# A change to a kernel

A Trainium2 kernel in raw Bass. Each change is traced through the code before it is run; then its result is given, and at the end why.

## The inputs

From the reference program:

~~~python
D_MODEL = 2048
BATCH = 1
SEQ = 1024
DEPTH = 1
CHUNK = 64
N_MEM = 256
EPS = 1e-6
ROPE_THETA = 10000.0
A_HEADS = 16
A_KV_HEADS = 2
A_GROUP = A_HEADS // A_KV_HEADS
A_HEAD_DIM = 64
A_WINDOW = 128
A_WIN_CHUNKS = A_WINDOW // CHUNK
A_WIDTH = A_HEADS * A_HEAD_DIM
B_HEADS = 4
B_NOPE = 128
B_ROPE = 64
B_V = 128
B_Q_RANK = 512
B_KV_RANK = 256
B_WIDTH = B_HEADS * B_V
Q_BLOCK = 128
M_HEADS = 4
M_HEAD_DIM = 128
M_WIDTH = M_HEADS * M_HEAD_DIM
MIX_WIDTH = A_WIDTH + B_WIDTH + M_WIDTH
IN_SPLITS = (A_WIDTH, A_KV_HEADS * A_HEAD_DIM, A_KV_HEADS * A_HEAD_DIM, A_WIDTH,
             B_Q_RANK, B_KV_RANK, B_ROPE, B_WIDTH,
             M_WIDTH, M_WIDTH)
IN_WIDTH = sum(IN_SPLITS)
kernel_name = 'hybrid_swa_mla_memxattn_gated_layer'
_drawn_inputs = setup_inputs
def setup_inputs(seed: int = 0) -> dict:
    key = jax.random.key(seed)
    ks = jax.random.split(key, 24)
    def nrm(k, shape, scale):
        return jax.random.normal(k, shape, dtype=jnp.float32) * scale
    def gain(k, shape):
        return 1.0 + 0.02 * jax.random.normal(k, shape, dtype=jnp.float32)
    x = nrm(ks[0], (BATCH, SEQ, D_MODEL), 1.0)
    mem = nrm(ks[1], (BATCH, N_MEM, D_MODEL), 1.0)
    offset = jax.random.randint(ks[2], (BATCH, 1), 0, 16, dtype=jnp.int32) * CHUNK
    positions = (offset + jnp.arange(SEQ, dtype=jnp.int32)[None, :]).astype(jnp.int32)
    return {
        'x': x,
        'mem': mem,
        'positions': positions,
        'g_in': gain(ks[3], (DEPTH, D_MODEL)),
        'w_in': nrm(ks[4], (DEPTH, D_MODEL, IN_WIDTH), D_MODEL ** -0.5),
        'a_g_q': gain(ks[5], (DEPTH, A_HEAD_DIM)),
        'a_g_k': gain(ks[6], (DEPTH, A_HEAD_DIM)),
        'a_sinks': nrm(ks[7], (DEPTH, A_HEADS), 0.5),
        'b_g_cq': gain(ks[8], (DEPTH, B_Q_RANK)),
        'b_w_q_up': nrm(ks[9], (DEPTH, B_Q_RANK, B_HEADS * (B_NOPE + B_ROPE)), B_Q_RANK ** -0.5),
        'b_g_ckv': gain(ks[10], (DEPTH, B_KV_RANK)),
        'b_w_kv_up': nrm(ks[11], (DEPTH, B_KV_RANK, B_HEADS * (B_NOPE + B_V)), B_KV_RANK ** -0.5),
        'b_g_q_nope': gain(ks[12], (DEPTH, B_NOPE)),
        'b_g_q_rope': gain(ks[13], (DEPTH, B_ROPE)),
        'b_g_k_nope': gain(ks[14], (DEPTH, B_NOPE)),
        'b_g_k_rope': gain(ks[15], (DEPTH, B_ROPE)),
        'm_g_mem': gain(ks[16], (DEPTH, D_MODEL)),
        'm_w_kv': nrm(ks[17], (DEPTH, D_MODEL, 2 * M_WIDTH), D_MODEL ** -0.5),
        'm_g_q': gain(ks[18], (DEPTH, M_HEAD_DIM)),
        'm_g_k': gain(ks[19], (DEPTH, M_HEAD_DIM)),
        'w_o': nrm(ks[20], (DEPTH, MIX_WIDTH, D_MODEL), MIX_WIDTH ** -0.5),
    }
def setup_inputs(seed=0):
    import zlib
    import numpy as np
    out = dict(_drawn_inputs(seed))
    spreads = {}
    factors = {'g_in': 8.0,
     'a_g_q': 8.0,
     'a_g_k': 8.0,
     'a_sinks': 8.0,
     'b_g_cq': 8.0,
     'b_g_ckv': 8.0,
     'b_g_q_nope': 8.0,
     'b_g_q_rope': 8.0,
     'b_g_k_nope': 8.0,
     'b_g_k_rope': 8.0,
     'm_g_mem': 8.0,
     'm_g_q': 8.0,
     'm_g_k': 8.0}
    for name, (base, spread) in spreads.items():
        noise = np.random.default_rng([zlib.crc32(name.encode()), seed]).standard_normal(out[name].shape)
        drawn = base * np.exp(spread * noise) if base else spread * noise
        out[name] = __import__('jax').numpy.asarray(drawn.astype(out[name].dtype))
    for name, factor in factors.items():
        out[name] = (out[name] * factor).astype(out[name].dtype)
    return out
~~~

## The kernel

This version passes the check below. Parts that the changes do not touch are left out, as marked.

~~~python
from contextlib import ExitStack
import concourse.bass as bass
import numpy as np
from concourse import mybir
F32 = mybir.dt.float32
F32R = mybir.dt.float32r
I32 = mybir.dt.int32
ALU = mybir.AluOpType
ACT = mybir.ActivationFunctionType
X = mybir.AxisListType.X
P = 128
D = 2048
SEQ = 1024
KT = D // P
# ... lines 15 to 21 left out
BH, BN, BR, BV = 4, 128, 64, 128
# ... lines 23 to 29 left out
TWO_PI = 2 * float(np.pi)
# ... lines 31 to 33 left out
_C2 = float(np.round((TWO_PI - _C1) * 2.0 ** 20) / 2.0 ** 20)
# ... lines 35 to 37 left out
CPG = KT // 2
CH_KR = NGROUP * CPG
CH_GATE = CH_KR + 2
NGV = 6
CH_MEM = CH_GATE + NGV * CPG
CH_OUT = CH_MEM + 2 * CPG
NCH = CH_OUT - NGV * CPG
NG = 4
GORDER = ((4, 5, 6, 0, 1, 2, 3, 7),) + (tuple(range(CPG)),) * (NGV - 1)
BUILDS = (("sums", 0), ("sums", 1), ("sums", 2), ("turn", 0), ("turn", 1), ("turn", 2), ("sums", 3), ("turn", 3))
NPAIR = KT // 2
OPV = NPAIR // 2
NCOL = D // (2 * P)
NVISIT = 2 * NCOL
NOUT = NVISIT * OPV
ZRING, HRING = 3, 2
# ... lines 54 to 59 stand in the diff
    if isinstance(value, int) and value <= 0:
        return
    e.wait_ge(sem, value)
class Steps:
    def __init__(self, engine, sem):
        self.engine, self.sem, self.n = engine, sem, 0
    def did(self, ins):
        ins.then_inc(self.sem, 1)
        self.n = self.n + 1
    def settle(self):
        self.engine.wait_ge(self.sem, self.n)
def pipelined(engine, n, body, steps=(), tail=2):
    before = [s.n for s in steps]
# ... lines 73 to 78 left out
    for last in range(n - tail, n):
        for s, b, k in zip(steps, before, per):
            s.n = b + last * k
        body(last)
def below(c, n):
    return c < n if isinstance(c, int) else True
def layer(nc, io):
    with ExitStack() as ctx:
# ... lines 87 to 100 left out
        def small(name, shape, dt=F32):
            size = int(np.prod(shape[1:])) * 4
            return at(name, shape, dt, region((size + 31) // 32 * 32))
        def inside(start, size):
            where = [start]
            def place(name, shape, dt=F32):
                t = at(name, shape, dt, where[0])
                where[0] += int(np.prod(shape[1:])) * 4
# ... lines 109 to 130 left out
        S = at("S", [P, 8, HALF], F32, RS)
# ... lines 132 to 153 left out
        ends = np.cumsum([n for _, n in row_names])
# ... lines 155 to 163 left out
        stack = small("stack", [P, BR])
# ... lines 165 to 174 left out
        nothing = small("nothing", [P, 1])
# ... lines 176 to 241 left out
        left_first = [at(f"left_first{u}", [P, 4, HALF], F32R, left_at[u][0]) for u in range(NPAIR)]
        left_second = [at(f"left_second{u}", [P, 3, HALF], F32R, left_at[u][1]) for u in range(NPAIR)]
        left_sum = [at(f"left_sum{u}", [P, 3, HALF], F32, left_at[u][2]) if u != 6 else None for u in range(NPAIR)]
        left_sumlo = [at(f"left_sumlo{u}", [P, 3, HALF], F32R, left_at[u][2]) if u != 6 else None for u in range(NPAIR)]
# ... lines 246 to 251 left out
        z = [at(f"z{i}", [P, 7, P], F32, z_at[i]) for i in range(ZRING)]
        z_lo = [at(f"z_lo{i}", [P, 7, P], F32R, z_at[i]) for i in range(ZRING)]
        zh_at = (R0 + 61440, RT + 8192)
        z_hi = [at(f"z_hi{i}", [P, 7, P], F32R, zh_at[i]) for i in range(HRING)]
        xq = at("xq", [P, 4, HALF], F32, small_at + 7680)
        part_a = at("part_a", [P, HALF], F32, small_at + 15872)
        part_b = at("part_b", [P, HALF], F32, small_at + 17920)
        assert small_at + 19968 <= nc.sbuf_usable_end
        ps = ctx.enter_context(nc.psum_tensor("ps", [P, 8, HALF], F32))
        def scratch(name, shape):
            return nc.dram_tensor(name, shape, F32, kind="Internal").ap()
# ... lines 263 to 272 left out
        w_loaded = [sem(f"w_loaded{i}") for i in range(RAW)]
        hi_ready, lo_ready, w_used = sem("hi_ready"), sem("lo_ready"), sem("w_used")
# ... lines 275 to 290 left out
        summed, p1_kept, drained = sem("summed"), sem("p1_kept"), sem("drained")
# ... lines 292 to 319 left out
        o_summed, o_drained = sem("o_summed"), sem("o_drained")
        x_added = sem("x_added")
        xq_moved = [sem(f"xq_moved{i}") for i in range(4)]
# ... lines 323 to 327 left out
        MEM_BANKS = ((P7, P6), (P3, P4))
        WARM = 19
        G_FREE = {P6: 1, P5: 2, P7: 3, P2: 4, P3: 5, P4: 6, PLAIN: 7}
# ... lines 331 to 343 left out
            return 8 + 4 * v + q
        def gate_stores(q, v):
            return 16 * (2 + v)
        def z_landed(c):
            return 16 * (len(range(c % ZRING, CH_OUT, RAW)) + c // ZRING + 1)
        def xq_in(visit):
# ... lines 350 to 359 stand in the diff
        def qr_steps(t):
            return t + min(t, SPLIT_TILES)
        @block.sync
        def _(sp):
            def load_w(n, slot, first=False, src=None):
                if not first:
                    sp.wait_ge(hi_ready, n - (RAW - 1))
                    sp.wait_ge(lo_ready, n - (RAW - 1))
                sp.dma_start(w_raw[:, slot, :], io["w"][n if src is None else src]).then_inc(w_loaded[slot], 16)
            def load_late(n):
                if n - RAW < CH_GATE:
                    sp.wait_ge(hi_ready, n - (RAW - 1))
                    sp.wait_ge(lo_ready, n - (RAW - 1))
                else:
                    sp.wait_ge(w_used, n - (RAW - 1))
                if is_gate(n):
                    v, i = gate_unit(n)
                    sp.dma_start(w_raw[:, n % RAW, 0:HALF], io["w_gate"][v * CPG + GORDER[v][i]]
                                 ).then_inc(w_loaded[n % RAW], 16)
                else:
                    sp.dma_start(w_raw[:, n % RAW, :], io["w"][n - NGV * CPG]).then_inc(w_loaded[n % RAW], 16)
            def load_x(k2):
                sp.dma_start(x_raw[:, 2 * k2:2 * k2 + 2, :],
                             io["xT"][2 * k2:2 * k2 + 2].rearrange("k p s -> p k s")).then_inc(x_loaded[k2], 16)
            sp.dma_start(w_raw[:, 0, 0:HALF], io["w"][0, :, 0:HALF]).then_inc(w0_loaded, 16)
            for half in range(2):
                tok = slice(half * HALF, (half + 1) * HALF)
                sp.dma_start(x_raw[:, 0, tok], io["xT"][0, :, tok]).then_inc(x0_loaded[half], 16)
            sp.dma_start(w_raw[:, 0, HALF:], io["w"][0, :, HALF:]).then_inc(w_loaded[0], 16)
            sp.dma_start(x_raw[:, 1, :], io["xT"][1]).then_inc(x_loaded[0], 16)
# ... lines 390 to 409 left out
            for n in range(CH_MEM + RAW, CH_OUT):
                load_w(n, n % RAW, src=n - NGV * CPG)
            sp.wait_ge(w_used, CH_MEM)
# ... lines 413 to 417 left out
            sp.wait_ge(w_used, CH_OUT)
# ... lines 419 to 445 left out
                sp.dma_start(c_q[:, par, :], mq_s[bass.ds(t * P, P), :]).then_inc(M.q_loaded[par], 16)
            sp.wait_ge(A.turned, NCHUNK)
            for t in range(6):
                load_mq(t, t % 2)
            sp.wait_ge(B.p_turned, len(BSTEPS))
            def load_z(c):
# ... lines 452 to 467 stand in the diff
            for t in range(6, TT):
                load_mq(t, t % 2)
# ... lines 470 to 482 stand in the diff
        def _(pool):
            steps = Steps(pool, pool_sem)
            g = nc.gpsimd
            steps.did(g.memset(ident[:], 0.0))
            steps.settle()
            g.affine_select(out=ident[:], in_=ident[:], compare_op=ALU.not_equal, fill=1.0, base=0,
# ... lines 489 to 491 left out
            pool.dma_start(row_gains[:], io["rows"].to_broadcast([P, row_gains.shape[-1]])).then_inc(consts_loaded, 16)
            pool.dma_start(late_gains[:], io["late"].to_broadcast([P, late_gains.shape[-1]])).then_inc(consts_loaded, 16)
            pool.dma_start(posi[:], io["positions"]).then_inc(consts_loaded, 16)
            for o in range(2):
                pool.dma_start(sinks[64 * o:64 * o + 64, :], io["sinks"][o:o + 1, :].to_broadcast([64, AJ])
# ... lines 497 to 505 left out
            for t in range(TT):
                wait(pool, nat_summed, t - 3)
                pool.dma_start(x_nat[:, t % 4, :], io["x"][t * P:(t + 1) * P, :]).then_inc(pool_loaded[t % 4], 16)
            pool.wait_ge(nat_summed, TT)
            steps.did(g.tensor_scalar(rs_col[:], rs_col[:], 1.0 / D, EPS, ALU.mult, ALU.add))
# ... lines 511 to 531 left out
            for v in range(NGV - 1):
                store_visit(v)
            last = CH_MEM - CPG
            pool.wait_ge(w_used, last + 2)
            for q in range(4):
                pool.dma_start(mem_raw[:, 4 * q:4 * q + 4, :], io["memT"][4 * q:4 * q + 4].rearrange("k p s -> p k s")
                               ).then_inc(pool_loaded[q], 16)
            pool.wait_ge(w_used, last + 4)
            pool.dma_start(m_nat[:], io["mem"].rearrange("t p n -> p t n")).then_inc(mem_nat_loaded, 16)
            pool.wait_ge(w_used, last + 5)
            pool.dma_start(uq_raw[:], io["w_q_up"].rearrange("k p n -> p k n")).then_inc(uq_loaded, 16)
            pool.wait_ge(w_used, last + 7)
            pool.dma_start(ukv_raw[:], io["w_kv_up"].rearrange("k p n -> p k n")).then_inc(ukv_loaded, 16)
            def last_times(q):
                i = gate_block(NGV - 1, q)
                pool.wait_ge(g_sig_ready, i + 1)
                g.tensor_tensor(gy[:, q, :], gy[:, q, :], g_sig[:, i % 2, :], ALU.mult).then_inc(g_done, 1)
                store_gate(i, q, 2 + 2 * NGV + q % 2, q // 2)
            root(8)
            pool.wait_ge(m_summed, 2)
            steps.did(g.tensor_scalar(ms_col[:], ms_col[:], 1.0 / D, EPS, ALU.mult, ALU.add))
# ... lines 553 to 564 left out
            for q in range(4):
                pool.wait_ge(g_stored[q], gate_stores(q, NGV))
# ... lines 567 to 577 left out
                wait(pool, M.gates_loaded, 16 * i)
                pool.wait_ge(B.gated, 3 * TT + 2 * i)
                tok = slice(2 * i * P, 2 * (i + 1) * P)
                pool.dma_start(mixed[:, AJ + BH + 2:KT, tok], gate_s[AJ + BH + 2:KT, :, tok].rearrange("j p s -> p j s")
                               ).then_inc(M.gates_loaded, 16)
            pool.wait_ge(B.p_turned, len(BSTEPS))
# ... lines 584 to 595 stand in the diff
        def _(act):
            a = nc.scalar
            act.dma_start(cols[:], io["cols"]).then_inc(g_loaded, 16)
            def high(n):
                if is_gate(n) and gate_pair(n) < NG:
                    act.wait_ge(z_made, gate_blocks_to(n))
                else:
                    act.wait_ge(w_loaded[n % RAW], 16 * (n // RAW + 1))
                if n >= CH_MEM:
                    act.wait_ge(w_used, n - 2)
                    a.activation(mw_hi[(n - CH_MEM) % 3][:], w_raw[:, n % RAW, :], ACT.Copy).then_inc(hi_ready, 1)
                    return
                wait(act, w_used, n - SPLIT + 1)
# ... lines 609 to 619 left out
            for c in range(CPG):
# ... lines 621 to 625 left out
                for k in X_TILES[c]:
                    if k == 0:
# ... lines 628 to 631 left out
                        act.wait_ge(w_loaded[0], 16)
# ... lines 633 to 639 left out
            def evacuate(group):
# ... lines 641 to 643 left out
                for t in range(TT):
                    if t < TT - 1:
                        act.wait_ge(acc_done, (TT - 1) * group + t + 1)
                    else:
                        act.wait_ge(w_used, CPG * (group + 1))
# ... lines 649 to 660 left out
            def sums_high(u):
                act.wait_ge(g_sums, BUILDS.index(("sums", u)) + 1)
# ... lines 663 to 668 left out
            def turn_high(u):
                act.wait_ge(g_sums, BUILDS.index(("turn", u)) + 1)
# ... lines 671 to 675 left out
            def keep_first(v):
                act.wait_ge(summed, 7 * v + 1)
                act.wait_ge(g_stored[0], gate_stores(0, v))
                a.activation(gy[:, 0, :], ps[:, P1, :], ACT.Copy).then_inc(p1_kept, 1)
# ... lines 680 to 698 left out
            act.wait_ge(w_used, CH_KR + 2)
            a.activation(kr_a[:], ps[:, 0:2, :].rearrange("p a n -> p (a n)"), ACT.Copy).then_inc(kr_raw, 1)
            for n in range(CH_GATE, CH_MEM):
# ... lines 702 to 713 left out
                if i == GORDER[v].index(NG - 1) + 1:
                    keep_first(v)
                if v == NGV - 1 and i >= 4:
                    memory_high(i - 4)
                if v == NGV - 1 and i == 6:
# ... lines 719 to 729 left out
            for c in range(1, CPG):
# ... lines 731 to 734 left out
                if c >= 6:
                    gate_sigmoid(gate_block(NGV - 1, c - 6))
# ... lines 737 to 749 left out
            for m in range(2):
# ... lines 751 to 754 left out
                for t in range(2):
                    act.wait_ge(mem_done, m + 1) if t == 0 else act.wait_ge(w_used, CH_MEM + CPG * (m + 1))
# ... lines 757 to 859 left out
            for step in range(TT):
                if step >= 1:
                    up_in(step)
                if step >= 2:
                    up_square(step - 2)
                if step >= 1:
                    up_out(step - 1)
                if step >= 3:
                    up_keep(step - 3)
                if step in (4, 5):
                    gate_sigmoid(gate_block(NGV - 1, step - 2))
# ... lines 871 to 884 left out
            def left_high(u, part):
                act.wait_ge(sums_made, u + 1)
                if part == 1 and u == 6:
                    for i in range(3):
                        ins = a.activation(left_second[u][:, i, :], left_s[u][i], ACT.Copy)
                    ins.then_inc(left_hi_made, 1)
                    return
                src, dst = (mixed[:, 2 * u:2 * u + 2, :], left_first[u][:]) if part == 0 else (left_sum[u][:], left_second[u][:])
                a.activation(flat(dst), flat(src), ACT.Copy).then_inc(left_hi_made, 1)
            def z_high(c):
                act.wait_ge(z_made, gate_blocks_to(CH_MEM - 1) + c + 1)
                act.wait_ge(w_used, CH_OUT + c - HRING + 1)
                a.activation(flat(z_hi[c % HRING][:]), flat(z[c % ZRING][:]), ACT.Copy).then_inc(hi_ready, 1)
# ... lines 898 to 904 left out
            for s in range(len(BSTEPS)):
# ... lines 906 to 915 left out
                if s in (14, 15):
                    left_high(0, s - 14)
                if s in (29, 30):
                    left_high(1, s - 29)
            def ahead(c):
                if c == 2:
                    act.wait_ge(B.pv, len(BSTEPS))
                if c in (2, 3):
                    left_high(2, c - 2)
                if c in (4, 5):
                    z_high(c - 4)
                if c in (6, 7):
                    left_high(3, c - 6)
# ... lines 929 to 932 left out
            for c in range(NOUT):
                visit = c // OPV
                if 2 <= c + 1 < NOUT:
                    z_high(c + 1)
                if c % OPV == OPV - 1:
                    act.wait_ge(o_summed, 6 * visit + 1)
                    wait(act, x_added, visit)
                    a.activation(part_a[:], ps[:, out_bank(visit, P1), :], ACT.Copy).then_inc(p1_kept, 1)
# ... lines 941 to 950 stand in the diff
            steps = Steps(dve, dve_sem)
            def do(ins):
                steps.did(ins)
                steps.settle()
            def low(n):
                dve.wait_ge(hi_ready, n + 1)
                if is_gate(n):
                    wide = gate_width(n)
                    v.tensor_tensor(w_rlo[:, n % RAW, 0:wide], w_raw[:, n % RAW, 0:wide],
                                    w_hi[:, n % SPLIT, 0:wide].bitcast(F32), ALU.subtract).then_inc(lo_ready, 1)
                    return
                if n >= CH_MEM:
                    v.tensor_tensor(mw_lo[(n - CH_MEM) % 3][:], w_raw[:, n % RAW, :],
                                    mw_hi[(n - CH_MEM) % 3][:].bitcast(F32), ALU.subtract).then_inc(lo_ready, 1)
                    return
                wait(dve, w_used, n - SPLIT + 1)
                v.tensor_tensor(w_lo[:, n % SPLIT, :], w_raw[:, n % RAW, :], w_hi[:, n % SPLIT, :].bitcast(F32),
                                ALU.subtract).then_inc(lo_ready, 1)
            dve.wait_ge(g_loaded, 16)
            for c in range(CPG):
# ... lines 971 to 976 left out
                for k in X_TILES[c]:
                    if k == 0:
# ... lines 979 to 985 left out
                        v.tensor_tensor(w_lo[:, 0, HALF:], w_raw[:, 0, HALF:], w_hi[:, 0, HALF:].bitcast(F32),
                                        ALU.subtract).then_inc(lo_ready, 1)
# ... lines 988 to 992 left out
            def angles():
# ... lines 994 to 1000 left out
                do(v.tensor_scalar(turns, turns, ROUND, None, ALU.add))
# ... lines 1002 to 1005 left out
                do(v.tensor_scalar(cos[:], sin[:], TWO_PI / 4, None, ALU.add))
# ... lines 1007 to 1010 left out
            def tables(gain):
                lo, hi = gain[:, 0:32], gain[:, 32:64]
                for k, (f, part) in enumerate(((cos, lo), (sin, hi), (cos, hi), (sin, lo))):
                    steps.did(v.tensor_tensor(tab[:, k], f[:], part.unsqueeze(1).to_broadcast([P, TT, 32]), ALU.mult))
                steps.settle()
            def rotary(src, dst, n, k, tmp):
# ... lines 1017 to 1029 left out
                else:
                    do(v.tensor_tensor(d2, d2, tmp, ALU.add))
            roots = [0]
            def mean_squares(pieces):
                for view, a, b, width in pieces:
                    steps.did(v.tensor_reduce(ss[:, a:b], view, X, ALU.add))
                steps.settle()
                for i, (view, a, b, width) in enumerate(pieces):
                    ins = v.tensor_scalar(ss[:, a:b], ss[:, a:b], 1.0 / width, EPS, ALU.mult, ALU.add)
                    if i + 1 < len(pieces):
                        steps.did(ins)
# ... lines 1041 to 1048 left out
            def post(group):
# ... lines 1050 to 1071 left out
                elif group in (G_AQ0, G_AQ1):
# ... lines 1073 to 1091 left out
                    def finish():
                        return (v.tensor_tensor(d2, d2, x1, ALU.add))
# ... lines 1094 to 1110 left out
            def group_gate_out(b):
# ... lines 1112 to 1117 left out
                else:
                    dve.wait_ge(w_used, CH_KR)
# ... lines 1120 to 1123 left out
            def whole_x(u, n):
                wait(dve, g_sums, built[0])
                do(v.tensor_tensor(g_x[:, 0:n, :], h_hi[:, 2 * u:2 * u + n, :].bitcast(F32),
                                   h_lo[:, 2 * u:2 * u + n, :].bitcast(F32), ALU.add))
            built = [0]
            x11, x21, x12, x22 = (g_x[:, k, half * HALF:(half + 1) * HALF] for k in range(2) for half in range(2))
            def build_sums(u):
                whole_x(u, 2)
                s1, s2, s4 = (gs[u][:, i, :] for i in range(3))
                do(v.tensor_tensor(s1, x21, x22, ALU.add))
# ... lines 1134 to 1136 left out
            def build_turn(u):
                if u < NG - 1:
                    whole_x(u, 1)
                else:
                    dve.wait_ge(g_sums, BUILDS.index(("sums", u)) + 1)
                v.tensor_tensor(g_x[:, 1, u % 2 * HALF:(u % 2 + 1) * HALF], x11, x21, ALU.subtract).then_inc(g_sums, 1)
                built[0] += 1
            def sums_low(u):
                dve.wait_ge(g_high, BUILDS.index(("sums", u)) + 1)
# ... lines 1146 to 1152 left out
            def turn_low(u):
                dve.wait_ge(g_high, BUILDS.index(("turn", u)) + 1)
                v.tensor_tensor(h_lo[:, 2 * u, HALF:], g_x[:, 1, u % 2 * HALF:(u % 2 + 1) * HALF],
                                h_hi[:, 2 * u, HALF:].bitcast(F32), ALU.subtract).then_inc(g_low, 1)
            def gate_z(n):
# ... lines 1158 to 1160 left out
                w11, w21, w22, w12, t1, t2, t4 = (w[:, i, :] for i in range(7))
                dve.wait_ge(w_loaded[n % RAW], 16 * (n // RAW + 1))
                do(v.tensor_tensor(t1, w12, w11, ALU.subtract))
                steps.did(v.tensor_tensor(t2, w22, t1, ALU.subtract))
                steps.did(v.tensor_tensor(w12, w22, w12, ALU.subtract))
                steps.settle()
                v.tensor_tensor(t4, w21, t2, ALU.subtract).then_inc(z_made, 1)
            def gate_partial(visit):
                dve.wait_ge(p1_kept, visit + 1)
                dve.wait_ge(summed, 7 * visit + 2)
                dve.wait_ge(g_stored[2], gate_stores(2, visit))
                v.tensor_tensor(gy[:, 2, :], ps[:, P6, :], gy[:, 0, :], ALU.add).then_inc(drained, 1)
# ... lines 1173 to 1175 left out
                v.tensor_tensor(gy[:, 1, :], ps[:, P5, :], gy[:, 2, :], ALU.add).then_inc(drained, 1)
# ... lines 1177 to 1179 left out
                steps.did(v.tensor_tensor(gy[:, 3, :], ps[:, P7, :], gy[:, 1, :], ALU.add))
                v.tensor_tensor(gy[:, 2, :], ps[:, P7, :], gy[:, 2, :], ALU.add).then_inc(drained, 1)
            def gate_add(visit, q):
# ... lines 1183 to 1187 left out
                else:
                    dve.wait_ge(w_used, CH_GATE + CPG * (visit + 1))
                v.tensor_tensor(gy[:, q, :], ps[:, (P2, P3, P4, PLAIN)[q], :], gy[:, q, :], ALU.add).then_inc(drained, 1)
# ... lines 1191 to 1206 left out
            def low_kr(n):
                dve.wait_ge(hi_ready, n + 1)
                second = lambda a, slot: a[:, slot, :].rearrange("p (k o d) -> p k o d", o=2, d=BR)[:, :, 1, :]
                v.tensor_tensor(second(w_hi, n % SPLIT), second(w_raw, n % RAW), second(w_hi, n % SPLIT).bitcast(F32),
                                ALU.subtract).then_inc(lo_ready, 1)
# ... lines 1212 to 1217 left out
            for group in range(1, NGROUP):
                todo = post(group - 1)
                for c in range(CPG):
                    low(group * CPG + c)
                    if c >= 1:
                        for step in todo[2 * c - 2:2 * c]:
                            step()
                    if group == G_GATE0 and c == 1:
                        v.tensor_tensor(stack[:], ident[:, 0:BR], ident[:, BR:2 * BR], ALU.add).then_inc(stacked, 1)
# ... lines 1227 to 1246 left out
            for n in range(CH_GATE, CH_MEM):
# ... lines 1248 to 1254 left out
                elif i == 0:
                    turn_low(0)
                    dve.wait_ge(g_low, BUILDS.index(("turn", 0)) + 1)
                    build_turn(2)
                    turn_low(1)
                elif i == 1:
                    turn_low(2)
                    dve.wait_ge(g_low, BUILDS.index(("turn", 2)) + 1)
# ... lines 1263 to 1269 left out
                if i == GORDER[visit].index(NG - 1) + 1:
                    gate_partial(visit)
                if visit == NGV - 1 and i >= 4:
# ... lines 1273 to 1276 left out
            for q in range(4):
                gate_add(NGV - 1, q)
# ... lines 1279 to 1285 left out
            for c in range(1, CPG):
# ... lines 1287 to 1301 left out
                if c in (3, 5):
                    gate_scale(NGV - 1, c // 2 - 1)
# ... lines 1304 to 1308 left out
            steps.did(v.memset(kr_l0[:, :, 1, :].bitcast(F32), 0.0))
            steps.did(v.tensor_copy(kr_hh[:, :, 0, :], kr_d[:, :, 0, :]))
# ... lines 1311 to 1332 left out
            gate_scale(NGV - 1, 2)
# ... lines 1334 to 1337 left out
            gate_scale(NGV - 1, 3)
# ... lines 1339 to 1343 left out
            def up_squares(t):
                square = u_fin[:, t % 2] if t < TT - 1 else u_last_sq
                rope, nope = square[:, 0:256], square[:, 256:1280]
                dve.wait_ge(u_sq, t + 1)
                wait(dve, u_rr, t)
                steps.did(v.tensor_reduce(ss[:, 0:8], nope.rearrange("p (h d) -> p h d", d=BN), X, ALU.add))
                steps.did(v.tensor_reduce(ss[:, 8:12], rope.rearrange("p (h d) -> p h d", d=BR), X, ALU.add))
                steps.settle()
                steps.did(v.tensor_scalar(ss[:, 0:8], ss[:, 0:8], 1.0 / BN, EPS, ALU.mult, ALU.add))
                steps.settle()
                v.tensor_scalar(ss[:, 8:12], ss[:, 8:12], 1.0 / BR, EPS, ALU.mult, ALU.add).then_inc(u_ms, 1)
            def up_norm(t):
# ... lines 1356 to 1358 left out
                steps.did(v.tensor_tensor(rope(u_out), rope(u_out), rr[:, 8:12].unsqueeze(2).to_broadcast([P, 4, BR]),
                                          ALU.mult))
                steps.did(v.tensor_tensor(nope(u_fin), nope(u_out), rr[:, 0:8].unsqueeze(2).to_broadcast([P, 8, BN]),
# ... lines 1362 to 1366 left out
                steps.did(v.tensor_tensor(d1, x1, table(0), ALU.mult))
                steps.did(v.tensor_tensor(u_tmp[:, 0], x2, table(1), ALU.mult))
                steps.did(v.tensor_tensor(d2, x2, table(2), ALU.mult))
                steps.did(v.tensor_tensor(u_tmp[:, 1], x1, table(3), ALU.mult))
                steps.settle()
                steps.did(v.tensor_tensor(d1, d1, u_tmp[:, 0], ALU.subtract))
                do(v.tensor_tensor(d2, d2, u_tmp[:, 1], ALU.add))
# ... lines 1374 to 1424 left out
            def a_maxima(par, first=False):
# ... lines 1426 to 1430 left out
                steps.did(v.tensor_tensor(st[:, par, 4, :], sinks[:], st[:, par, 0, :], ALU.subtract))
                return v.tensor_scalar(st[:, par, 1, :], st[:, par, 0, :], -SCALE_A, None, ALU.mult)
            def a_normal(par):
                do(v.tensor_tensor(st[:, par, 2, :], st[:, par, 2, :], st[:, par, 4, :], ALU.add))
# ... lines 1435 to 1449 left out
            def m_maxima(par):
                sc = ps[:, 2 + 2 * par:4 + 2 * par, :].rearrange("p a (g k) -> p (a g) k", k=NMEM)
                do(v.tensor_reduce(st[:, par, 0, 0:MH], sc, X, ALU.max))
                return v.tensor_scalar(st[:, par, 1, 0:MH], st[:, par, 0, 0:MH], -SCALE_M, None, ALU.mult)
            def m_normal(par):
                do(v.reciprocal(st[:, par, 3, 0:MH], st[:, par, 2, 0:MH]))
# ... lines 1456 to 1467 stand in the diff
            maximum(A, 0, 0, first=True)
            up_keep(TT - 2)
            up_norm(TT - 1)
            maximum(A, 1, 1)
            up_keep(TT - 1)
            pipelined(dve, NCHUNK // 2, tiles_of(A, NCHUNK, after=B), [steps])
            flat = lambda a: a.rearrange("p a n -> p (a n)")
            def left_sums(u, part):
# ... lines 1476 to 1478 left out
                if part == 0:
                    do(v.tensor_tensor(s1, a21, a22, ALU.add))
# ... lines 1481 to 1484 left out
            def left_low(u, part):
                dve.wait_ge(left_hi_made, 2 * u + part + 1)
                if part == 1 and u == 6:
                    for i in range(3):
                        ins = v.tensor_tensor(left_slo[u][i], left_s[u][i], left_second[u][:, i, :].bitcast(F32), ALU.subtract)
                    ins.then_inc(left_lo_made, 1)
                    return
                dst, src, hi = ((flat(mixed_lo[:, 2 * u:2 * u + 2, :]), flat(mixed[:, 2 * u:2 * u + 2, :]), left_first[u][:])
                                if part == 0 else (flat(left_sumlo[u][:]), flat(left_sum[u][:]), left_second[u][:]))
                v.tensor_tensor(dst, src, flat(hi).bitcast(F32), ALU.subtract).then_inc(left_lo_made, 1)
            def z_low(c):
                dve.wait_ge(hi_ready, CH_OUT + c + 1)
                v.tensor_tensor(flat(z_lo[c % ZRING][:]), flat(z[c % ZRING][:]), flat(z_hi[c % HRING][:]).bitcast(F32),
                                ALU.subtract).then_inc(lo_ready, 1)
# ... lines 1499 to 1502 left out
            for s in range(len(BSTEPS)):
# ... lines 1504 to 1517 left out
                if s in (22, 23):
                    left_low(0, s - 22)
                if s in (27, 28):
                    left_sums(1, s - 27)
                if s in (30, 31):
                    left_low(1, s - 30)
            def ahead(c):
# ... lines 1525 to 1532 left out
                if c in (5, 7):
                    left_low(2, c // 7)
# ... lines 1535 to 1537 left out
                m_tiles(i)
            gate(M, TT - 1, 1, TT // 2 - 1)
            def drain(visit, out, p, other):
                if p == P4:
                    dve.wait_ge(w_used, CH_OUT + OPV * (visit + 1))
                else:
# ... lines 1544 to 1582 stand in the diff
                if c in (5, 13, 21):
                    for part in range(2):
                        left_sums(4 + c // 8, part)
                if c in (9, 10):
                    left_low(4, c - 9)
# ... lines 1588 to 1602 stand in the diff
        def _(pe):
            mm = nc.tensor.matmul
            def three(out, a_hi, a_lo, b_hi, b_lo, start, stop):
                mm(out, a_hi, b_hi, start=start, stop=False)
                mm(out, a_hi, b_lo, start=False, stop=False)
                return mm(out, a_lo, b_hi, start=False, stop=stop)
            def token_group(g, n0, tok_parts=None, gates=False):
                for c in range(CPG):
                    slot, n = c % SPLIT, n0 + c
                    if tok_parts != 0 or c > 0:
                        pe.wait_ge(lo_ready, n + 1)
                    for kk in range(2):
                        k = 2 * c + kk
                        if tok_parts == 0 and c == 0:
                            pe.wait_ge(w0_ready, 2) if kk == 0 else pe.wait_ge(lo_ready, 1)
# ... lines 1618 to 1637 left out
                    ins.then_inc(w_used, 1)
# ... lines 1639 to 1646 left out
            for k in range(KT):
                n, w = CH_KR + k // CPG, slice(k % CPG * P, (k % CPG + 1) * P)
                if k % CPG == 0:
                    pe.wait_ge(lo_ready, n + 1)
# ... lines 1651 to 1656 left out
                if k % CPG == CPG - 1:
                    ins.then_inc(w_used, 1)
            def gate_product(n, p, start, stop):
                u, r, i = gate_pair(n), RIGHT[p], LEFT[p]
# ... lines 1661 to 1670 left out
            for n in range(CH_GATE, CH_MEM):
                visit, i = gate_unit(n)
                order, u = GORDER[visit], gate_pair(n)
                plain_first, last = order[0] >= NG, i == CPG - 1
                pe.wait_ge(lo_ready, n + 1)
                if u < NG:
                    if visit == 0:
                        pe.wait_ge(g_low, BUILDS.index(("turn", u)) + 1)
                    for p in (P1, P6, P5, P7, P2, P3, P4):
                        own = p in (P1, P6, P5, P7)
# ... lines 1681 to 1683 left out
                        elif start and p == P1:
                            pe.wait_ge(p1_kept, visit)
# ... lines 1686 to 1688 left out
                else:
# ... lines 1690 to 1693 left out
                    for bank, half, right in ((P2, 0, (0, 1)), (P3, 0, (3, 2)), (P4, 1, (0, 1)), (PLAIN, 1, (3, 2))):
                        tok = slice(half * HALF, (half + 1) * HALF)
                        for k in range(2):
                            col = slice(right[k] * P, (right[k] + 1) * P)
                            ins = three(ps[:, bank, :], w_hi[:, n % SPLIT, col], w_rlo[:, n % RAW, col],
                                        h_hi[:, 2 * u + k, tok], h_lo[:, 2 * u + k, tok],
                                        u == NG and k == 0 and (bank == PLAIN or plain_first), last and k == 1)
                        if last and bank != PLAIN:
                            ins.then_inc(summed, 1)
                ins.then_inc(w_used, 1)
# ... lines 1704 to 1714 left out
            for m in range(2):
                for c in range(CPG):
                    n = CH_MEM + CPG * m + c
                    pe.wait_ge(lo_ready, n + 1)
                    for kk in range(2):
# ... lines 1720 to 1722 left out
                        for t in range(2):
                            if k == 0:
                                pe.wait_ge(drained, 7 * (NGV - 1) + G_FREE[P7] if m == 0 else 7 * NGV)
# ... lines 1726 to 1730 left out
                    ins.then_inc(w_used, 1)
                    if (m, c) == (0, 1):
# ... lines 1733 to 1735 left out
                        for t in range(TT):
                            ins = mm(ps[:, 2, t * BR:(t + 1) * BR], kr_again[:, t * P:(t + 1) * P], stack[:], start=True,
# ... lines 1738 to 1878 left out
            def begin(at_, last, n_last, k):
                if k >= 1:
                    pe.wait_ge(last.exp, n_last - 2 + k)
# ... lines 1882 to 1927 left out
            for step in range(TT):
                if step >= 1:
                    up_in(step)
                    up(step - 1)
                if step >= 3:
                    up_back(step - 3)
# ... lines 1934 to 1973 left out
                        pe.wait_ge(A.gated, NCHUNK)
                    value(B, s - 1, (s - 1) % 2, None)
                turn_p(B, s, s % 2)
            def left_low(u, p):
                i = LEFT[p]
                if i < 4:
# ... lines 1980 to 1986 stand in the diff
                ins = three(ps[:, out_bank(visit, p), :], hi[:, r, :], lo[:, r, :], left, left_low(u, p), c % OPV == 0, last)
                if last and p != P4:
                    ins.then_inc(o_summed, 1)
                return ins
            def out_begun(part):
                if part == 0:
                    pe.wait_ge(lo_ready, CH_OUT + 1)
                    pe.wait_ge(left_lo_made, 2)
                    pe.wait_ge(M.qT, TT)
                    product(0, P1)
                elif part == 1:
                    pe.wait_ge(M.exp, TT)
                    product(0, P5)
                    product(0, P7)
                else:
                    product(0, P2)
                    product(0, P3)
            last_b = (B, len(BSTEPS) - 1, 1, None)
# ... lines 2005 to 2011 stand in the diff
                    product(0, P4)
                    pe.wait_ge(M.gated, TT)
                    ins = product(0, P6)
# ... lines 2015 to 2027 stand in the diff
    from concourse.bass_utils import run_bass_kernel_spmd
    f = lambda a: np.ascontiguousarray(np.asarray(a))
    tiles = lambda a: a.reshape(-1, P, a.shape[-1])
    x0, mem0 = f(x)[0], f(mem)[0]
    w = f(w_in)[0]
    cuts = np.cumsum([AH * AD, AKV * AD, AKV * AD, AH * AD, BQR, BKVR, BR, BH * BV, MH * MD, MH * MD])
    aq, ak, av, ag, cq, ckv, kr, bg, mq, mg = np.split(w, cuts[:-1], axis=1)
    paired = lambda a: a.reshape(a.shape[0], AKV, AJ, AD).transpose(0, 2, 1, 3).reshape(a.shape[0], -1)
    wo = f(w_o)[0]
    wo = np.concatenate([paired(wo[:AH * AD].T).T, wo[AH * AD:]], 0)
# ... lines 2038 to 2040 left out
    front = np.concatenate([ak, av, ckv, cq, paired(aq), mq, paired(ag), bg, mg], 1)
    split = NGROUP * HALF
    gate_blocks = front[:, split:].reshape(CPG, 2, P, NGV, 2, P).transpose(3, 0, 2, 1, 4, 5)
    w_gate = np.stack([gate_blocks[:, :, :, 0, 0], gate_blocks[:, :, :, 1, 0], gate_blocks[:, :, :, 1, 1],
                       gate_blocks[:, :, :, 0, 1]], 3).reshape(NGV * CPG, P, HALF)
    stream = np.concatenate([
        chunks(front[:, :split]),
        np.concatenate([kr, kr], 1).reshape(2, CPG, P, P).transpose(0, 2, 1, 3).reshape(2, P, CPG * P),
        chunks(f(m_w_kv)[0]),
    ], 0)
    assert stream.shape[0] == NCH
    q_up = f(b_w_q_up)[0].reshape(BQR, BH, BN + BR)
    q_up = np.concatenate([q_up[:, :, :BN].reshape(BQR, -1), q_up[:, :, BN:].reshape(BQR, -1)], 1)
# ... lines 2054 to 2060 stand in the diff
        "positions": f(positions)[0].reshape(TT, P).T.astype(np.int32),
        "sinks": f(a_sinks)[0].reshape(AKV, AJ // 2, 2).transpose(2, 0, 1).reshape(2, AJ),
        "cols": np.concatenate([f(g_in)[0].reshape(KT, P).T, f(m_g_mem)[0].reshape(KT, P).T, f(b_g_q_nope).T,
                                f(b_g_k_nope).T], 1),
        "late": np.concatenate([f(b_g_q_rope), f(b_g_k_rope), f(m_g_k)], 1),
        "rows": np.concatenate([f(a_g_q), f(a_g_k), f(b_g_cq), f(b_g_ckv), f(m_g_q), (10000.0 ** (-np.arange(0, AD, 2, dtype=np.float64) / AD)
                                           ).astype(np.float32)[None]], 1),
    }
    nc = bacc.Bacc("TRN2", target_bir_lowering=False, num_devices=1, dynamic_dma_scratch_size=2048)
    sent, io = {}, {}
    for name, a in arrays.items():
        a = np.ascontiguousarray(a)
        sent[f"in_{name}"] = a
        io[name] = nc.dram_tensor(f"in_{name}", a.shape, mybir.dt.from_np(a.dtype), kind="ExternalInput").ap()
    io["yT"] = nc.dram_tensor("out_y", (KT, P, SEQ), F32, kind="ExternalOutput").ap()
    layer(nc, io)
    r = run_bass_kernel_spmd(nc, [sent], core_ids=[0])
    return np.ascontiguousarray(r.results[0]["out_y"].reshape(D, SEQ).T).reshape(1, SEQ, D)
~~~

## The check

Each version is built for the chip and then run in the instruction-level simulator with its race detector on. The run must end, and the outputs must be finite and agree with the reference within bounds. A version can fail by a data race, a semaphore race, a deadlock, NaN or inf, wrong values, a read of memory that it has not written, or a refusal by the build. The simulator fills memory that was never written with NaN and refuses most reads of bytes that still belong to an earlier tile.

## Change 1, to the kernel above

~~~diff
--- before.py
+++ after.py
@@ -54,6 +54,7 @@
 P1, P6, P5, P7, P2, P3, P4, PLAIN = range(8)
 LEFT = {P1: 0, P7: 1, P2: 2, P4: 3, P5: 4, P6: 5, P3: 6}
 RIGHT = {P1: 0, P2: 1, P3: 2, P7: 3, P5: 4, P6: 5, P4: 6}
+ZPART = {P5: 0, P1: 1, P7: 2, P3: 3, P2: 4, P6: 5, P4: 6}
 RAW = 3
 SPLIT = 2
 def wait(e, sem, value):
@@ -350,10 +351,12 @@
             return 32 * visit + 16
         def unit(c):
             return c // OPV // NCOL * OPV + c % OPV
-        DRAINS = (P6, P5, P7, P1, P7, P2, P3, P4)
-        NDRAIN = len(DRAINS) + 1
+        D_P1, D_P6, D_P5, D_P7, D_P7_AGAIN, D_P2, D_P3, D_XQ3, D_P4 = range(1, 10)
+        NDRAIN = D_P4
+        FREED = {P1: D_P1, P6: D_P6, P5: D_P5, P7: D_P7_AGAIN, P2: D_P2, P3: D_P3, P4: D_P4}
+        STORED = (D_P2, D_P3, D_P4, D_XQ3)
         def drained_to(visit, p):
-            return NDRAIN * visit + len(DRAINS) - DRAINS[::-1].index(p)
+            return NDRAIN * visit + FREED[p]
         def out_bank(visit, p):
             return (7 * visit + p) % 8
         SPLIT_TILES = TT - 3
@@ -452,16 +455,16 @@
                 sp.wait_ge(w_used, CH_OUT + c - ZRING + 1)
                 if c == 2:
                     sp.wait_ge(B.pv, len(BSTEPS))
-                sp.dma_start(z[c % ZRING][:, 0:4, :], io["w_out"][c // OPV % NCOL * NPAIR + unit(c)]).then_inc(w_loaded[c % ZRING], 16)
+                sp.dma_start(z[c % ZRING][:, 1:5, :], io["w_out"][c // OPV % NCOL * NPAIR + unit(c)]).then_inc(w_loaded[c % ZRING], 16)
             def quad(a, visit, q):
                 return a[2 * (visit % NCOL) + q % 2, :, q // 2 * HALF:(q // 2 + 1) * HALF]
             def load_xq(visit, quads):
                 for q in quads:
                     wait(sp, xq_moved[q], 32 * visit)
                     sp.dma_start(xq[:, q, :], quad(io["xT"] if visit < NCOL else y_s, visit, q)).then_inc(xq_moved[q], 16)
-            def store_y(visit):
-                for q in range(4):
-                    sp.wait_ge(o_drained, NDRAIN * visit + 6 + q)
+            def store_y(visit, quads):
+                for q in quads:
+                    sp.wait_ge(o_drained, NDRAIN * visit + STORED[q])
                     sp.dma_start(quad(y_s if visit < NCOL else io["yT"], visit, q), xq[:, q, :]).then_inc(xq_moved[q], 16)
             for c in range(2):
                 load_z(c)
@@ -470,13 +473,15 @@
             for c in range(2, NOUT):
                 load_z(c)
                 if c >= OPV and c % OPV == 2:
-                    store_y(c // OPV - 1)
+                    store_y(c // OPV - 1, (0, 1))
                 if c % OPV == 3:
+                    if c >= OPV:
+                        store_y(c // OPV - 1, (3, 2))
                     load_xq(c // OPV, (0, 1))
                 if c >= OPV and c % OPV == 0:
                     load_xq(c // OPV - 1, (2, 3))
             load_xq(NVISIT - 1, (2, 3))
-            store_y(NVISIT - 1)
+            store_y(NVISIT - 1, (0, 1, 3, 2))
             for q in range(4):
                 sp.wait_ge(xq_moved[q], 32 * NVISIT)
         @block.gpsimd
@@ -584,12 +589,12 @@
             pool.dma_start(mixed[:, AJ + BH:AJ + BH + 2, :], gate_s[AJ + BH:AJ + BH + 2].rearrange("j p s -> p j s")
                            ).then_inc(late_gates, 16)
             for c in range(NOUT):
-                w11, w21, w22, w12, t1, t2, t4 = (z[c % ZRING][:, i, :] for i in range(7))
+                parts = z[c % ZRING]
+                t1, w22, w21, t2, t4 = (parts[:, i, :] for i in (0, 3, 4, 5, 6))
                 pool.wait_ge(w_loaded[c % ZRING], z_landed(c))
-                steps.did(g.tensor_tensor(t1, w12, w11, ALU.subtract))
+                steps.did(g.tensor_tensor(parts[:, 0:3:2, :], parts[:, 2:4, :], parts[:, 1:3, :], ALU.subtract))
                 steps.settle()
                 steps.did(g.tensor_tensor(t2, w22, t1, ALU.subtract))
-                steps.did(g.tensor_tensor(w12, w22, w12, ALU.subtract))
                 steps.settle()
                 g.tensor_tensor(t4, w21, t2, ALU.subtract).then_inc(z_made, 1)
         @block.scalar
@@ -941,10 +946,15 @@
                 if c in (6, 14):
                     for part in range(2):
                         left_high(4 + c // 8, part)
-                if c in (29, 30):
-                    act.wait_ge(w_used, CH_OUT + c)
-                    for part in range(2):
-                        left_high(c - 23, part)
+                if c == 29:
+                    act.wait_ge(w_used, CH_OUT + 29)
+                    left_high(6, 0)
+                    left_high(6, 1)
+                if c == 30:
+                    act.wait_ge(w_used, CH_OUT + 30)
+                    left_high(7, 0)
+                if c == 32:
+                    left_high(7, 1)
         @block.vector
         def _(dve):
             v = nc.vector
@@ -1456,12 +1466,13 @@
                 return v.tensor_tensor(c_p[:, par], c_p[:, par], st[:, par, 3, 0:MH].unsqueeze(2)
                                        .to_broadcast([P, MH, NMEM]), ALU.mult)
             for step in range(TT):
+                if step >= 1:
+                    up_squares(step - 1)
                 if step >= 3:
                     up_keep(step - 3)
                 if step + 1 < TT:
                     up_in(step + 1)
                 if step >= 1:
-                    up_squares(step - 1)
                     up_norm(step - 1)
             up_squares(TT - 1)
             up_keep(TT - 3)
@@ -1544,39 +1555,41 @@
                     dve.wait_ge(o_summed, 6 * visit + (P1, P6, P5, P7, P2, P3).index(p) + 1)
                 v.tensor_tensor(out, ps[:, out_bank(visit, p), :], other, ALU.add).then_inc(o_drained, 1)
             def first_sums(visit):
+                dve.wait_ge(p1_kept, NGV + visit + 1)
+                dve.wait_ge(xq_moved[0], xq_in(visit))
+                drain(visit, xq[:, 0, :], P1, xq[:, 0, :])
+                drain(visit, part_a[:], P6, part_a[:])
+            def second_sums(visit):
                 at_ = NDRAIN * visit
-                dve.wait_ge(p1_kept, NGV + visit + 1)
-                drain(visit, part_a[:], P6, part_a[:])
-                dve.wait_ge(o_drained, at_ + 1)
+                dve.wait_ge(o_drained, at_ + D_P6)
                 drain(visit, part_b[:], P5, part_a[:])
                 drain(visit, part_a[:], P7, part_a[:])
-                dve.wait_ge(xq_moved[0], xq_in(visit))
-                drain(visit, xq[:, 0, :], P1, xq[:, 0, :])
-                dve.wait_ge(o_drained, at_ + 2)
+                dve.wait_ge(o_drained, at_ + D_P5)
                 dve.wait_ge(xq_moved[1], xq_in(visit))
                 steps.did(v.tensor_tensor(xq[:, 1, :], part_b[:], xq[:, 1, :], ALU.add))
                 drain(visit, part_b[:], P7, part_b[:])
-                dve.wait_ge(o_drained, at_ + 4)
                 drain(visit, xq[:, 0, :], P2, xq[:, 0, :])
                 steps.settle()
                 drain(visit, xq[:, 1, :], P3, xq[:, 1, :])
             def last_sums(visit):
                 at_ = NDRAIN * visit
-                dve.wait_ge(o_drained, at_ + 5)
+                dve.wait_ge(o_drained, at_ + D_P7_AGAIN)
                 dve.wait_ge(xq_moved[2], xq_in(visit))
                 v.tensor_tensor(xq[:, 2, :], part_a[:], xq[:, 2, :], ALU.add).then_inc(x_added, 1)
+                dve.wait_ge(xq_moved[3], xq_in(visit))
+                v.tensor_tensor(xq[:, 3, :], part_b[:], xq[:, 3, :], ALU.add).then_inc(o_drained, 1)
                 dve.wait_ge(x_added, visit + 1)
                 drain(visit, xq[:, 2, :], P4, xq[:, 2, :])
-                dve.wait_ge(xq_moved[3], xq_in(visit))
-                v.tensor_tensor(xq[:, 3, :], part_b[:], xq[:, 3, :], ALU.add).then_inc(o_drained, 1)
             for c in range(NOUT):
                 visit, i = divmod(c, OPV)
+                if i == OPV - 1:
+                    first_sums(visit)
                 if 2 <= c + 1 < NOUT:
                     z_low(c + 1)
+                if i == OPV - 1:
+                    second_sums(visit)
                 if i == 0 and visit >= 1:
                     last_sums(visit - 1)
-                if i == OPV - 1:
-                    first_sums(visit)
                 if c == 0:
                     left_low(3, 0)
                     left_low(3, 1)
@@ -1588,15 +1601,15 @@
                 if c in (17, 18):
                     left_low(5, c - 17)
                 if c == 29:
+                    left_low(6, 0)
+                if c == 30:
                     dve.wait_ge(w_used, CH_OUT + 29)
                     left_sums(7, 0)
                     left_sums(7, 1)
-                if c == 30:
-                    left_low(6, 0)
                 if c == 32:
                     left_low(6, 1)
+                if c == 33:
                     left_low(7, 0)
-                if c == 33:
                     left_low(7, 1)
             last_sums(NVISIT - 1)
         @block.tensor
@@ -1980,7 +1993,7 @@
                     return mixed_lo[:, 2 * u + i // 2, i % 2 * HALF:(i % 2 + 1) * HALF]
                 return left_slo[u][i - 4]
             def product(c, p):
-                visit, u, r, last = c // OPV, unit(c), RIGHT[p], c % OPV == OPV - 1
+                visit, u, r, last = c // OPV, unit(c), ZPART[p], c % OPV == OPV - 1
                 hi, lo = z_hi[c % HRING], z_lo[c % ZRING]
                 i = LEFT[p]
                 left = left_first[u][:, i, :] if i < 4 else left_second[u][:, i - 4, :]
@@ -2005,7 +2018,8 @@
             pipelined(pe, TT // 2, tiles_of(M, TT, before=last_b, beside=out_begun))
             out_begun(2)
             value(M, TT - 1, 1, TT // 2 - 1)
-            for c in range(NOUT):
+            order = (P1, P6, P5, P7, P2, P3, P4)
+            for c in range(NOUT - 2):
                 visit, u = c // OPV, unit(c)
                 pe.wait_ge(lo_ready, CH_OUT + c + 1)
                 if c == 0:
@@ -2015,13 +2029,26 @@
                 else:
                     if visit % NCOL == 0:
                         pe.wait_ge(left_lo_made, 2 * u + 2)
-                    for p in (P1, P6, P5, P7, P2, P3, P4):
+                    for p in order:
                         if c % OPV == 0 and p != P1:
                             pe.wait_ge(o_drained, drained_to(visit - 1, p - 1))
                         elif c % OPV == 0 and visit >= 2:
                             pe.wait_ge(o_drained, drained_to(visit - 2, P4))
                         ins = product(c, p)
                 ins.then_inc(w_used, 1)
+            c = NOUT - 2
+            pe.wait_ge(lo_ready, CH_OUT + c + 1)
+            for p in order[:4]:
+                product(c, p)
+            pe.wait_ge(lo_ready, CH_OUT + c + 2)
+            for p in order[:4]:
+                product(c + 1, p)
+            for p in order[4:]:
+                ins = product(c, p)
+                if p == P4:
+                    ins.then_inc(w_used, 1)
+                ins = product(c + 1, p)
+            ins.then_inc(w_used, 1)
 def kernel(x, mem, positions, g_in, w_in, a_g_q, a_g_k, a_sinks, b_g_cq, b_w_q_up, b_g_ckv, b_w_kv_up, b_g_q_nope,
            b_g_q_rope, b_g_k_nope, b_g_k_rope, m_g_mem, m_w_kv, m_g_q, m_g_k, w_o):
     import concourse.bacc as bacc
@@ -2054,7 +2081,7 @@
     kv_up = f(b_w_kv_up)[0].reshape(BKVR, BH, BN + BV)
     kv_up = np.concatenate([kv_up[:, :, :BN].reshape(BKVR, -1), kv_up[:, :, BN:].reshape(BKVR, -1)], 1)
     w_out = wo.reshape(NPAIR, 2, P, NCOL, 2, P).transpose(3, 0, 2, 1, 4, 5)
-    w_out = np.stack([w_out[:, :, :, 0, 0], w_out[:, :, :, 1, 0], w_out[:, :, :, 1, 1], w_out[:, :, :, 0, 1]], 3)
+    w_out = np.stack([w_out[:, :, :, 0, 0], w_out[:, :, :, 0, 1], w_out[:, :, :, 1, 1], w_out[:, :, :, 1, 0]], 3)
     arrays = {
         "w": stream, "w_gate": w_gate, "w_out": w_out.reshape(NOUT, P, 4, P), "xT": tiles(x0.T), "memT": tiles(mem0.T), "mem": tiles(mem0), "x": x0,
         "w_q_up": tiles(q_up), "w_kv_up": tiles(kv_up),
~~~

### Trace

1. The diff, hunk by hunk.
 - `ZPART` maps product to z slot.
 - `D_*`, `FREED` and `STORED` renumber `o_drained`.
 - `load_z` now fills slots 1:5. `store_y` takes a list of quads and is split between c%4==2 and c%4==3.
 - Pool: one two-slot subtract replaces two subtracts.
 - ACT: `left_high(6/7)` is spread over c=29, 30 and 32.
 - DVE: `up_squares` moves earlier in its loop. `first_sums` is split, with `z_low` between the halves. `last_sums` is reordered, and `left_low`/`left_sums` move around c=29..33.
 - PE: `product` uses `ZPART`, and the last two chunks are interleaved.
 - Host: `w_out` is stacked in a new order.

2. Constants. KT=16, so NPAIR=8, OPV=4, NCOL=8, NVISIT=16, NOUT=64. CH_OUT offsets are written as +n below.

3. Do z slots and host order agree? The host stacks (0,0),(0,1),(1,1),(1,0), where it had w11,w21,w22,w12. Slots 1..4 therefore hold w11,w12,w22,w21. The Pool op writes slots 0 and 2 from slots (2,3) minus (1,2): slot 0 = w12-w11 = t1, slot 2 = w22-w12. Then t2 = slot3-slot0 goes to 5 and t4 = slot4-t2 to 6. Old `RIGHT`: P1 w11, P2 w21, P3 w22, P7 w22-w12, P5 t1, P6 t2, P4 t4. `ZPART` gives 1,4,3,2,0,5,6, the same operands. Values match.

4. Is the overlap inside that op safe? Slot 2 is in0 of the first row and is read there before the second row starts. In the second row it is in1 at the element being replaced. Row order 0 then 1 never reads a replaced element. Both operands are SBUF float32 on GpSimd with partitions in dim 0 and shape [128,2,128] on each side. `steps.settle()` precedes t2, and another precedes t4. All seven slots are written before `z_made`.

5. Slot ownership on reuse. `load_z(c)` waits w_used +(c-2), so chunk c-3 has been read. Pool's slot 0 write follows `w_loaded`, hence the same wait. For the first three chunks slot 4 is now written by DMA, formerly by Pool a little later. `z_at` and the prior tenants are left out, so only the B.p_turned and B.pv waits can be seen. Nothing printed shows a conflict.

6. `o_drained` by hand for visit v, base 9v. `first_sums`: P1 is 1, P6 is 2. `second_sums`: P5 3, P7 4, P7 again 5, P2 6, P3 7. `last_sums`: xq3 8, P4 9. These equal range(1,10) as named. `STORED`=(6,7,9,8) points to the last write of quads 0,1,2,3.

7. PSUM reuse. `out_bank` is (7v+p)%8. Visit v's P6 takes visit v-1's P1 bank and waits for 9(v-1)+1. P5 waits 2, P7 3, P2 waits for P7's second read at 5, P3 6, P4 7. Visit v's P1 takes P4 of v-2 and waits 9. P1's bank has two readers, ACT's copy and DVE's drain, but DVE waits `p1_kept` first. Neither a collision nor an early overwrite results.

8. Buffers in the sums. P5 reads part_a after count 2. xq1 reads part_b after count 3. The removed wait on at_+4 guarded xq0, whose write is now count 1, covered by the wait for 2. P2's drain therefore sees it. P3 follows `steps.settle()`. In `last_sums`, part_a and part_b are final at count 5, which is waited for; xq2's add is then awaited through `x_added` before P4. ACT rewrites part_a only after `x_added` ≥ v, and part_b's next write follows 9(v+1)+2. Arithmetic: xq0 = x+P1+P2, xq1 = x+P1+P6+P5+P3, as before.

9. Does `first_sums` before `z_low` deadlock? At c=7, DVE needs P1 and P6 of chunk 7. PE needs `z_low(7)`, done at c=6. `p1_kept` follows ACT's `z_high(8)`, which needs w_used +7 and Pool's chunk 8. SP must load 8 after its c=7 stores, which need `last_sums(0)`, executed by DVE at c=4. xq_moved[0] for visit 1 is loaded at SP c=7 after the c=6 store. Nothing depends on `z_low(8)`; the ring of waits is open.

10. SP middle and end. At c=6 the stores await 6 and 7 of visit 0, from DVE c=3. At c=7 they await 8 and 9. xq 2,3 for visit 0 were loaded at SP c=4. `load_xq` waits 32v for each quad, so it never overtakes a store. At the end, `load_xq(15,(2,3))` waits 480, satisfied by visit 14's stores at c=63. The final waits at 512 match 16 loads plus 16 stores of 16 each.

11. Left units. ACT makes (6,0),(6,1),(7,0),(7,1), counts 13..16. DVE lows come in the same order at c=29, 32, 33, 33. The early `left_low(6,0)` lost DVE's own w_used +29 wait, but it waits left_hi_made 13, which ACT raises after waiting +29. `left_sums(7)` at DVE c=30 keeps its wait. ACT's `left_high(7,0)` at c=30 waits sums_made 8, and DVE reaches it after `z_low(31)`, whose `z_high(31)` ACT issued first. `left_high(7,1)` at ACT c=32 follows `z_high(33)`, hence +32. PE chunk 34 needs 14 (DVE c=32), and chunk 35 needs 16 (c=33). DVE c=33 itself needs only +33 through `z_high(34)`. No cycle forms.

12. `up_squares` moved. At DVE step s it waits u_sq ≥ s, from ACT's `up_square(s-1)` at ACT step s+1, behind ACT `up_in(s+1)` and `up_keep(s-3)`. Could ACT need DVE's `up_in(s+1)` or `up_keep(s-3)`, now later? Those bodies are left out. PE's `up(s-1)` needs an input DVE handled at step s-2. PE's `up_in(s+1)` comes before `up(s)`, so the printed order shows no need for DVE's `up_in(s+1)`. This closes only as far as the printed order goes. The ss reductions still settle.

13. PE tail. The loop ends at c=61. Chunk 62 issues P1,P6,P5,P7, then 63 the same, then P2,P3,P4 pairwise. Each bank still receives 62 before 63, and start is false for both. o_summed still rises in the order P1,P6,P5,P7,P2,P3. lo_ready for 63 comes from DVE c=62, and `z_high(63)` needs only w_used +62, chunk 61. z_hi slots 0 and 1 and z_lo slots 2 and 0 are distinct. w_used rises on 62's P4, then on 63's P4. The TensorE page in the Trainium skill says matmuls complete in program order, so both increments are sound.

14. Weighing. No fault is found. The riskiest new access is the two-slot subtract overwriting slot 2, closed by its row order and by `ZPART`. Remaining doubt rests on the unseen up-projection waits and the tenants beneath z slot 4. A pass is forecast.

Verdict before the run: it passes the check (chance of passing: 82 in 100).

### Result

The version passed the check. It also gave the right result on a Trainium2 chip.

## Why change 1 passed

A near version failed with a data race:

~~~text
PsumBankConflict: PSUM bank conflict (core 0): Activation READ(ps) and the earlier DVE READ(ps) both use PSUM bank 0, partitions 0-31, and nothing orders them: the earlier instruction is DVE instruction #1010 and engine Activation is only synchronized with DVE instructions through #1009.
Prior Instruction I-5080 : DVE TensorTensor wait:S[o_summed]>=1 out=[dt.float32@xq_203_set:[[2048, 128], [1, 512]]] in=[dt.float32@ps_set:[[4096, 128], [1, 512]], dt.float32@xq_203_set:[[2048, 128], [1, 512]]] op=AluOpType.add  update:S[o_drained]++1
[cut]
~~~

From that version to this one:

~~~diff
--- before.py
+++ after.py
@@ -354,5 +354,5 @@
         D_P1, D_P6, D_P5, D_P7, D_P7_AGAIN, D_P2, D_P3, D_XQ3, D_P4 = range(1, 10)
         NDRAIN = D_P4
-        FREED = {P1: D_P6, P6: D_P6, P5: D_P5, P7: D_P7_AGAIN, P2: D_P2, P3: D_P3, P4: D_P4}
+        FREED = {P1: D_P1, P6: D_P6, P5: D_P5, P7: D_P7_AGAIN, P2: D_P2, P3: D_P3, P4: D_P4}
         STORED = (D_P2, D_P3, D_P4, D_XQ3)
         def drained_to(visit, p):
@@ -1556,8 +1556,7 @@
                 v.tensor_tensor(out, ps[:, out_bank(visit, p), :], other, ALU.add).then_inc(o_drained, 1)
             def first_sums(visit):
-                at_ = NDRAIN * visit
+                dve.wait_ge(p1_kept, NGV + visit + 1)
                 dve.wait_ge(xq_moved[0], xq_in(visit))
                 drain(visit, xq[:, 0, :], P1, xq[:, 0, :])
-                dve.wait_ge(p1_kept, NGV + visit + 1)
                 drain(visit, part_a[:], P6, part_a[:])
             def second_sums(visit):
~~~

The easiest place to break is visit 0's P1 bank. Two engines read it: ACT in `a.activation(part_a[:], ps[:, out_bank(visit, P1), :], ACT.Copy)` and DVE in the drain of P1 into `xq[:, 0, :]`. `dve.wait_ge(p1_kept, NGV + visit + 1)` now stands ahead of that drain, so ACT's copy has finished before DVE reads.

The near version put that wait after the P1 drain. Both engines then waited for `o_summed`, and DVE also for `xq_moved[0]`, but DVE did not wait for ACT's copy, and the message shows an unordered DVE read and Activation read of bank 0. The DVE side is the P1 drain, by its `S[o_summed]>=1` and its xq output. The Activation instruction is cut off in the message and is likely the copy to `part_a`.

The deciding rule is in the message and in the skill's PSUM page: two engines may not use one bank and quadrant unordered, even when both only read.

The same wait makes `FREED`'s `P1: D_P1` sound. Count 1 now implies that both readers are done, so PE may overwrite the bank. The near version needed `P1: D_P6`, because the P6 drain was the first one to come after `p1_kept`. The new wait order paired with the old `D_P6` is not run.

The trace in hindsight. The forecast was right. Step 7 decided it: it named both readers of the P1 bank and the `p1_kept` wait that orders them, and it recounted the bank rotation and the release counts. The recounts hold for `ZPART` in step 3, drains 1 to 9 in step 6, the 480 and 512 in step 10, the left counts 13 to 16 in step 11 and the ring slots in step 13. Step 5 (tenants under z slot 4) and step 12 (bodies of the up-projection) rested on left-out lines. The pass settles both doubts for this program in the simulator, and the chip run gave the right result. Step 14 called the Pool overlap the riskiest access, while the near run shows the P1 bank was at least as exposed.

To carry over. When a drain of a PSUM bank is moved ahead of other work, check that it is still ordered against every other engine that reads the same bank and quadrant, reads included. Then check that the count which frees the bank implies all of those readers.
